# A change to a kernel

A Trainium2 kernel in raw Bass. Each change is traced through the code before it is run; then its result is given, and at the end why.

## The inputs

From the reference program:

~~~python
D_MODEL = 1024
BATCH = 1
SEQ = 256
DEPTH = 1
MEM_TOKENS = 256
EPS = 1e-6
MLA_HEADS = 8
MLA_NOPE = 64
MLA_ROPE = 32
MLA_V = 64
MLA_Q_RANK = 256
MLA_KV_RANK = 128
ROPE_BASE = 10000.0
Q_BLOCK = 128
HY_WIDTH = D_MODEL - MLA_HEADS * MLA_V
HY_ORDER = 2
HY_DIRS = 2
HY_BANDS = 16
HY_EMB = 1 + 2 * HY_BANDS
HY_FFN = 64
HY_TARGET = 1e-2
HY_FAST_PCT = 0.3
HY_SLOW_PCT = 1.5
OFF_Q = 0
OFF_KV = OFF_Q + MLA_Q_RANK
OFF_KR = OFF_KV + MLA_KV_RANK
OFF_HY = OFF_KR + MLA_ROPE
IN_COLS = OFF_HY + 3 * HY_WIDTH
MEM_HEADS = 4
MEM_HEAD_DIM = D_MODEL // MEM_HEADS
N_GROUPS = 4
EXPERTS_PER_GROUP = 8
TOP_K_IN_GROUP = 2
D_EXPERT = 256
D_MIX = D_MODEL
D_LRU = D_MIX // 2
D_ATTN = D_MIX - D_LRU
N_LRU_BLOCKS = 8
LRU_BLOCK = D_LRU // N_LRU_BLOCKS
CONV_WIDTH = 4
LRU_C = 8.0
N_HEADS = 8
HEAD_DIM = D_ATTN // N_HEADS
MOBA_BLOCK = 256
MOBA_TOPK = 3
Q_CHUNK = 32
REL_BUCKETS = 32
REL_MAX_DIST = 128
N_EXPERTS = N_GROUPS * EXPERTS_PER_GROUP
EXPERT_TOPK = 2
MOE_ROWS = 128
N_MOD = 6
def setup_inputs(seed=0):
    out = dict(first_inputs(seed))
    for name, value in second_inputs(seed + 1).items():
        if name != "x":
            out[name + "_2"] = value
    return out
def setup_inputs(seed=0):
    import zlib
    import numpy as np
    out = dict(_drawn_inputs(seed))
    spreads = {}
    factors = {'q_norm_g': 2.975,
     'hy_freq': 5.737,
     'attn_out_g': 3.166,
     'hy_out_g': 2.954,
     'cross_norm_g': 8.0,
     'mem_norm_g': 5.685,
     'ffn_norm_g': 3.702,
     'b_route_group': 7.656,
     'b_route_expert': 4.25,
     'final_norm_g': 20.798,
     'b_ada_2': 3.617,
     'conv_b_2': 8.0,
     'w_gate_a_2': 3.259,
     'b_gate_a_2': 64.0,
     'b_gate_x_2': 23.312,
     'rel_bias_2': 2.814,
     'norm_lru_g_2': 94.589,
     'norm_attn_g_2': 79.118,
     'ln1_b_2': 2.69,
     'b_router_group_2': 38.42,
     'b_router_expert_2': 60.756,
     'ln2_b_2': 2.76}
    for name, (base, spread) in spreads.items():
        noise = np.random.default_rng([zlib.crc32(name.encode()), seed]).standard_normal(out[name].shape)
        drawn = base * np.exp(spread * noise) if base else spread * noise
        out[name] = __import__('jax').numpy.asarray(drawn.astype(out[name].dtype))
    for name, factor in factors.items():
        out[name] = (out[name] * factor).astype(out[name].dtype)
    return out
~~~

## The kernel

This version passes the check below. Parts that the changes do not touch are left out, as marked.

~~~python
from contextlib import ExitStack
import concourse.bass as bass
import numpy as np
from concourse import mybir
F32 = mybir.dt.float32
F32R = mybir.dt.float32r
I32 = mybir.dt.int32
ALU = mybir.AluOpType
ACT = mybir.ActivationFunctionType
AXX = mybir.AxisListType.X
P = 128
S = 256
D = 1024
KD = D // P
TT = S // P
H1, NOPE, ROPE, VD = 8, 64, 32, 64
# ... lines 17 to 21 left out
XH, XHD = 4, 256
# ... lines 23 to 25 left out
NPAIR = 2 * S
WIN = 64
SORTED = NPAIR + WIN
# ... lines 29 to 59 left out
def _tables():
# ... lines 61 to 85 left out
    scale = (NOPE + ROPE) ** -0.5
# ... lines 87 to 89 left out
    th = 2 * np.pi * tt * ff / (2 * S)
# ... lines 91 to 117 left out
UNITS = [("filt", 2048 + 2048 + 512 + 256 + 256 + 64 + 64), ("lat", KD * LAT), ("hy0", KD * HW), ("hy1", KD * HW), ("hy2", KD * HW),
         ("mla", 2 * H1 * P + H1 * NOPE + H1 * VD)] \
    + [(f"ada{i}", 4096) for i in range(6)] \
# ... lines 121 to 127 stand in the diff
GU = 2 * KD * FE
FEAT = S + 2 * FFN
STAGES = [("f1", 1), ("f2", 1), ("f3_0", 4), ("hT", 4), ("sp0", 5), ("f3_1", 4), ("lat", 2), ("sp1", 5),
# ... lines 131 to 133 left out
for _h in range(H1):
# ... lines 135 to 142 left out
for _h in range(XH):
    STAGES += ([(f"ada{6 + _h}", 1)] if _h < 2 else []) + [(f"xT{_h}", 1)] \
        + ([(f"adac{6 + _h}", 1)] if _h < 2 else []) + ([(f"xs{_h + 2}", 1)] if _h + 2 < XH else []) + [(f"xv{_h}", 1)]
STAGES += [("mo", 4)]
def _moe_stages(b):
    ada = [[(f"ada{i}", 1), (f"adac{i}", 1)] if b == 1 else [] for i in (8, 9)]
    return [(f"rT{b}", 4), (f"rt{b}", 1)] + ada[0] + [(f"cnt{b}", 1)] + ada[1] + [("bias", 1)] * (b == 1) + [(f"gx{b}", 8), (f"swT{b}", 2)] \
        + [("g2r", 2)] * (b == 2) + [(f"yTa{b}", 4), (f"sct{b}", 4), (f"yTb{b}", 4)]
# ... lines 151 to 162 stand in the diff
for _name, _w, *_at in STAGES:
    for _j in range(_w):
# ... lines 165 to 169 left out
for _s, _st in (("mk", "mk"), ("mv", "mv"), ("wo", "wo"), ("mq", "mq"), ("mo", "mo")):
    LAST.update({f"{_s}0": (_st, 1), f"{_s}1": (_st, 3)})
LAST.update({f"ada{_i}": (f"adac{_i}", 0) for _i in range(12)})
# ... lines 173 to 185 stand in the diff
    n = 0
    for name, w in order:
        if name == tag:
            return n + (w if t is None else t + 1)
        n += w
    raise KeyError(tag)
def two_blocks(nc, A, out):
    ctx = ExitStack()
    with ctx:
        def sb(name, shape, dt=F32):
            return ctx.enter_context(nc.sbuf_tensor(name, shape, dt))
        made = {}
        def sem(name):
            if name not in made:
                made[name] = ctx.enter_context(nc.semaphore(name))
            return made[name]
        tab = sb("tab", [P, NTAB])
# ... lines 203 to 209 stand in the diff
        biasr, zero32 = [keep[:, 0:36], keep[:, 36:72]], keep[:, 72:104]
        mod = sb("mod", [P, 48])
        cm = sb("cm", [P, KD, 32])
# ... lines 213 to 226 left out
        HT = three(HTf[:, :], KD)
        XN = three(XNf[:, :], TT)
# ... lines 229 to 231 left out
            return col[0:rows, COL_AT[name] + k:COL_AT[name] + k + w]
        ident, ones, stack = T("ident"), T("ones"), T("stack")
# ... lines 234 to 240 stand in the diff
            return arena[:, at:at + n]
        dft = area(0, 2048)
# ... lines 243 to 268 left out
        low_x, low_m = three(XNf[:, :], KD), three(area(12288, 2048), KD)
# ... lines 270 to 280 left out
        xn_high = three(area(KD * SORTED + NPAIR, 2048), TT)
        xn_low = three(area(KD * SORTED + NPAIR + 2048, 2048), TT)
        ytok_low = three(area(at + 1536, NPAIR // P * D), NPAIR // P)
        diag2, g2row = three(HTf[:, 0:1024], KD), HTf[:, 1024:2048]
# ... lines 285 to 291 left out
        xc, rg, ig, aa, th, hh, gy, sq = [three(area(3072 + 1024 * i, 1024), 4) for i in range(8)]
        diag1 = three(area(10240, 1024), KD)
# ... lines 294 to 296 left out
        score = area(15872, 384)
# ... lines 298 to 302 left out
        def take(pe, stage, j=0):
            b, use = place(stage, j)
            assert use == taken[b], (stage, j, taken)
            taken[b] += 1
            if use:
                pe.wait_ge(sem(f"bank_free{b}"), use)
            return bank[b]
        def full(last, stage, j=0):
            last.then_inc(sem(f"bank_full{place(stage, j)[0]}"), 1)
        def got(eng, stage, j=0):
            b, use = place(stage, j)
            eng.wait_ge(sem(f"bank_full{b}"), use + 1)
            return bank[b]
        def free(last, stage, j=0):
            last.then_inc(sem(f"bank_free{place(stage, j)[0]}"), 1)
        def ready(eng, stage, j=0):
            b, use = place(stage, j)
            eng.wait_ge(sem(f"bank_free{b}"), use + 1)
# ... lines 321 to 342 left out
        def R(ap):
            return bass.AP(rounded[ap.tensor.name], ap.offset, ap.ap)
# ... lines 345 to 351 left out
        def high(act, name, chunks):
            arrived(act, name)
            for c in chunks:
                if c >= 2:
                    if name in ("wp0", "wp1") and c == 3:
                        got(act, f"wpa{name[2]}", 1)
                    else:
                        act.wait_ge(sem("w_used"), 2 * SPLIT.index(name) + c - 1 - (name == "wp1"))
                w, h = part_at(name, c)
                nc.scalar.activation(R(h), w, ACT.Copy).then_inc(sem("w_high"), 1)
        def low(dve, name, chunks):
            for c in chunks:
                dve.wait_ge(sem("w_high"), chunks_to(name, c))
                w, h = part_at(name, c)
                nc.vector.tensor_tensor(R(w), w, R(h), ALU.subtract).then_inc(sem("w_low"), 1)
# ... lines 367 to 375 left out
        nmax, rsum, rinv = three(stat(16), H1), three(stat(16), H1), three(stat(16), H1)
        xmax, xsum, xinv = three(stat(8), XH), three(stat(8), XH), three(stat(8), XH)
        amax, asum, ainv = three(stat(16), H1), three(stat(16), H1), three(stat(16), H1)
        bn_ = [[stat(12) for _ in range(TT)] for _ in range(4)]
        mv_ = [three(stat(4), TT) for _ in range(4)]
# ... lines 381 to 386 stand in the diff
        L = three(route(72), TT)
        gmx, gex, gsum, pgrp = route(2), three(route(8), TT), route(2), route(2)
# ... lines 389 to 453 left out
        def _(pe):
# ... lines 455 to 458 left out
                    pe.wait_ge(sem("normed"), upto(NORMS, ready_sem, t))
# ... lines 460 to 464 left out
            def banks_of(stage):
                return [(stage, j) for j in range(4)]
# ... lines 467 to 499 left out
            def channel_chunk(stage, u, name, c, ps, x, x_low, src):
                ready(pe, *src[c])
                pe.wait_ge(sem("w_low"), chunks_to(name, c))
                wl, wh = part_at(name, c)
                for a in range(2):
                    k = 2 * c + a
                    for i in range(4):
                        o = slice(i * P, (i + 1) * P)
                        last = three_pass(ps[i // 2][:, (i % 2) * S:(i % 2 + 1) * S],
                                          ((wh[:, a, o], wl[:, a, o]), (x[:, k, :], x_low[:, k, :])),
                                          k == 0 and i % 2 == 0, k == KD - 1 and i % 2 == 1)
                        if k == KD - 1 and i % 2:
                            full(last, stage, 2 * u + i // 2)
                if c < 2:
                    last.then_inc(sem("w_used"), 1)
# ... lines 515 to 677 left out
                        pe.wait_ge(sem("normed"), upto(NORMS, "ao_n" if j < 2 else "z_n", t))
# ... lines 679 to 740 left out
                pe.wait_ge(sem("xn_low"), TT * b)
# ... lines 742 to 878 left out
            def gate_row(stage, dg, ready_sem):
                pe.wait_ge(sem(ready_sem), 1)
                for j in range(2):
                    ps = take(pe, stage, j)
                    full(mm(ps[:, :], ones, dg[:, 4 * j:4 * j + 4, :].rearrange("p a b -> p (a b)"),
                            start=True, stop=True), stage, j)
# ... lines 885 to 909 left out
            def first_scores(c):
                if c == 1:
                    all_ready("aq", 2)
# ... lines 913 to 918 stand in the diff
                    wp_ps[u] = [take(pe, f"wpa{u}", t) for t in range(TT)]
                pe.wait_ge(sem("w_low"), chunks_to(f"wp{u}", c))
                wl, wh = part_at(f"wp{u}", c)
                for a in range(2):
                    i = 2 * c + a
                    for t in range(TT):
                        tok = slice(t * P, (t + 1) * P)
                        last = three_pass(wp_ps[u][t][:, :], ((loT[:, i, tok], lo_low[:, i, tok]), (wh[:, a, :], wl[:, a, :])),
                                          i == 0, i == 3)
                        if i == 3:
                            full(last, f"wpa{u}", t)
                if c == 0:
                    last.then_inc(sem("w_used"), 1)
# ... lines 932 to 943 left out
            def token_sums(stage, src):
                ps = take(pe, stage)
                for t in range(TT):
# ... lines 947 to 969 stand in the diff
                for c in range(3):
                    last = tr(ps[:, c * P:(c + 1) * P], prob2[:, h % 2, c * P:(c + 1) * P], ident)
                full(last, f"aT{h}")
                if h + 2 < H1:
# ... lines 974 to 984 left out
                if h % 2:
# ... lines 986 to 992 stand in the diff
            token_sums("ass", th)
# ... lines 994 to 998 left out
        def _(act):
            A_ = nc.scalar.activation
            steps = [0]
            def link(ins):
                steps[0] += 1
                ins.then_inc(sem("act_step"), 1)
                act.wait_ge(sem("act_step"), steps[0])
            squared = [0]
            def square(junk_, src, total):
# ... lines 1008 to 1010 left out
                A_(junk_, src, ACT.Square, accum_out=total).then_inc(sem("squares"), 1)
# ... lines 1012 to 1029 left out
            A_(mod[:, 0:8], C("c_2", 0, 8), ACT.Silu).then_inc(sem("silu_c"), 1)
# ... lines 1031 to 1042 left out
            def hyena_conv(third):
                if third:
                    got(act, f"hyT{third - 1}", 1)
                for j in range(2):
                    ps = got(act, f"hy{third}", j)
                    for a in range(2):
                        i = 4 * third + 2 * j + a
                        A_(conv_t[:, 2 * j + a, :], ps[:, a * S:(a + 1) * S], ACT.Identity,
                           scale=C("hy_conv_w", 12 + i), bias=C("hy_conv_b", i)).then_inc(sem("mid_tap"), 1)
# ... lines 1052 to 1060 left out
            def high_evac(stage, dst, n, scale, bias=None):
                for j in range(n):
                    ps = got(act, stage, j)
                    for a in range(2):
                        k = 2 * j + a
                        src = ps[:, a * S:(a + 1) * S]
                        if scale is None:
                            last = A_(R(dst[:, k, :]), src, ACT.Copy)
                        elif bias is None:
                            last = A_(R(dst[:, k, :]), src, ACT.Copy, scale=scale(k))
                        else:
                            last = A_(R(dst[:, k, :]), src, ACT.Identity, scale=scale(k), bias=bias(k))
                    last.then_inc(sem("x_high"), 1)
# ... lines 1074 to 1117 left out
            for h in range(H1):
# ... lines 1119 to 1124 left out
                for t in range(TT):
                    last = A_(prob[:, h % 2, t, :], ps[:, t * S:(t + 1) * S], ACT.Exp, bias=nmax[:, h, t:t + 1],
                              accum_out=rsum[:, h, t:t + 1])
# ... lines 1128 to 1166 left out
                A_(R(oT[:, 2 * h:2 * h + 2, :]), three(ps[:, :], 2), ACT.Copy).then_inc(sem("x_high"), 1)
            for h in range(XH):
# ... lines 1169 to 1172 left out
                for t in range(TT):
                    last = A_(prob[:, h % 2, t, :], ps[:, t * S:(t + 1) * S], ACT.Exp, bias=xmax[:, h, t:t + 1],
                              scale=float(XHD ** -0.5), accum_out=xsum[:, h, t:t + 1])
# ... lines 1176 to 1193 left out
            def moe(b):
# ... lines 1195 to 1202 left out
                    A_(R(xn_high[:, t, :]), XN[:, t, :], ACT.Copy).then_inc(sem("xn_high"), 1)
# ... lines 1204 to 1222 left out
                for j in range(2):
                    ps = got(act, f"swT{b}", j)
                    for a in range(2):
                        last = A_(spare[:, 2 * j + a, :], ps[:, a * S:(a + 1) * S], ACT.Copy,
                                  accum_out=pair_w[:, 2 * j + a:2 * j + a + 1])
                    last.then_inc(sem("x_high"), 1)
# ... lines 1229 to 1259 left out
                with act.If(n > 0):
                    with act.Fori(0, n) as j:
                        act.wait_ge(sem(f"extra_gu{b}"), j + 1)
                        A_(gu_sb, gu_bank[:, :], ACT.Copy).then_inc(sem(f"extra_gs{b}"), 1)
# ... lines 1264 to 1266 left out
                        A_(d_sb[:, 0:512], d_bank[0][:, :], ACT.Copy).then_inc(sem(f"extra_d{b}"), 1)
                if b == 1:
                    link(A_(dev_f, ones[:, 0:TT], ACT.Sqrt))
                for j in range(8):
                    ps = got(act, (f"yTa{b}", f"yTb{b}")[j // 4], j % 4)
                    A_(R(ytok[:, j // 2, (j % 2) * 512:(j % 2 + 1) * 512]), ps[:, :], ACT.Copy,
                       scale=pair_w[:, j // 2:j // 2 + 1]).then_inc(sem("x_high"), 1)
            moe(1)
            def deviation(t):
                act.wait_ge(sem("moments"), t + 1)
                ready(act, "sct1", 2 * t + 1)
                A_(dev_u[:, t:t + 1], mv_[0][:, t, 1:2], ACT.Sqrt, bias=eps_f[:, t:t + 1]).then_inc(sem("dev"), 1)
# ... lines 1279 to 1287 left out
            A_(dev_f, eps_f, ACT.Sqrt, scale=float(1 / (EPS2 * ALPHA ** 2))).then_inc(sem("dev"), 1)
            act.wait_ge(sem("bias_out"), 16)
            for o, nk in ((0, S), (S, P)):
# ... lines 1291 to 1297 stand in the diff
            high(act, "win2", (0, 1))
            for j in range(2):
                ps = got(act, "xl", j)
                for a in range(2):
                    i = 2 * j + a
                    A_(xc[:, i, :], ps[:, a * S:(a + 1) * S], ACT.Identity, scale=C("conv_w_2", 12 + i),
                       bias=C("conv_b_2", i)).then_inc(sem("last_tap"), 1)
# ... lines 1305 to 1316 left out
            for i in range(4):
                A_(th[:, i, :], rg[:, i, :], ACT.Tanh, scale=sp8[:, i:i + 1])
            high(act, "win3", (3,))
# ... lines 1320 to 1329 stand in the diff
                    got(act, f"aT{h - 2}")
                A_(prob2[:, h % 2, 0:P], score[:, 0:P], ACT.Exp, bias=amax[:, h, 0:1],
                   accum_out=asum[:, h, 0:1]).then_inc(sem("a_prob"), 1)
                A_(prob2[:, h % 2, P:P + S], score[:, P:P + S], ACT.Exp, bias=amax[:, h, 1:2],
                   accum_out=asum[:, h, 1:2]).then_inc(sem("a_prob"), 1)
            def attention_out(i):
                ps = got(act, f"ap{i}")
                if i == 0:
                    act.wait_ge(sem("lru_in"), 1)
# ... lines 1339 to 1381 stand in the diff
        def _(dve):
            V = nc.vector
            steps = [0]
            def link(ins):
                steps[0] += 1
                ins.then_inc(sem("dve_step"), 1)
                dve.wait_ge(sem("dve_step"), steps[0])
# ... lines 1389 to 1392 left out
            def normalised(tag, src, dst, rstd, done):
                dve.wait_ge(sem("roots"), upto(ROOTS, tag))
                for t in range(TT):
                    V.tensor_scalar(dst(t), src(t), rstd[:, t:t + 1], None, ALU.mult).then_inc(sem("normed"), 1)
                norm_done(done)
            def moments_of(i, t):
                link(V.bn_stats(bn_[i][t][:, 0:6], X[:, t, 0:512]))
                link(V.bn_stats(bn_[i][t][:, 6:12], X[:, t, 512:1024]))
                V.bn_aggr(mv_[i][:, t, :], bn_[i][t][:, :].rearrange("p (a b) -> p a b", a=2)).then_inc(sem("moments"), 1)
            def moments(i):
# ... lines 1403 to 1417 left out
            x_highs = [0]
            def low_evac(stage, hi, dst, n, scale, bias=None, early=True):
# ... lines 1420 to 1424 left out
                    dve.wait_ge(sem("x_high"), x_highs[0])
# ... lines 1426 to 1528 left out
            dve.wait_ge(sem("roots"), upto(ROOTS, "lkv"))
# ... lines 1530 to 1634 left out
            def x_out(h):
                ps = got(dve, f"xv{h}")
                x_highs[0] += 1
                dve.wait_ge(sem("x_high"), x_highs[0])
# ... lines 1639 to 1664 left out
            def moe(b):
                if b == 1:
                    normalised("r", lambda t: X[:, t, :], lambda t: XN[:, t, :], rstd_r, "xn_r1")
                    gain, shift = (lambda k: C("ffn_norm_g", k)), None
# ... lines 1669 to 1674 stand in the diff
                lg = three(ps[:, 0:128], TT)[:, :, 0:G + NE]
                free(V.tensor_tensor(L, lg, biasr[b - 1].unsqueeze(1).broadcast_to([P, TT, G + NE]), ALU.add), f"rt{b}")
# ... lines 1677 to 1693 left out
                V.tensor_tensor(m2, i2, m1, ALU.subtract).then_inc(sem("e_diff"), 1)
# ... lines 1695 to 1727 left out
                if b == 1:
                    modulation(9)
# ... lines 1730 to 1735 stand in the diff
                        last = V.tensor_scalar(xsT[:, k, 0:NPAIR], ps[:, :], gain(k), None, ALU.mult)
# ... lines 1737 to 1739 left out
                for j in range(2):
                    ps = got(dve, f"swT{b}", j)
                    x_highs[0] += 1
                    dve.wait_ge(sem("x_high"), x_highs[0])
# ... lines 1744 to 1854 left out
                for j in range(8):
# ... lines 1856 to 1858 left out
                    dve.wait_ge(sem("x_high"), x_highs[0])
# ... lines 1860 to 1864 left out
            def gained(j):
                ps = got(dve, "sct1", j)
                if j % 2 == 0:
                    dve.wait_ge(sem("squares"), upto(SQUARES, "f", j))
                cols = slice((j % 2) * 512, (j % 2 + 1) * 512)
                V.tensor_tensor(X[:, j // 2, cols], ps[:, :], ROW[:, cols], ALU.mult).then_inc(sem("f_gain"), 1)
            def gained_moments(t):
                dve.wait_ge(sem("f_gain"), 2 * t + 2)
                moments_of(0, t)
                dve.wait_ge(sem("squares"), upto(SQUARES, "f", 2 * t + 1))
# ... lines 1875 to 1879 left out
            def block2_start(t):
                dve.wait_ge(sem("dev"), t + 1)
                link(V.reciprocal(rstd_n[0][:, t:t + 1], dev_u[:, t:t + 1]))
                V.tensor_scalar(XN[:, t, :], X[:, t, :], mv_[0][:, t, 0:1], rstd_n[0][:, t:t + 1],
                                ALU.subtract, ALU.mult).then_inc(sem("normed"), 1)
# ... lines 1885 to 1892 left out
            block2_start(1)
# ... lines 1894 to 1902 stand in the diff
            dve.wait_ge(sem("dev"), TT + 1)
            V.reciprocal(scale_f, dev_f)
            low(dve, "win0", (2, 3))
            low(dve, "win2", (0, 1))
# ... lines 1907 to 1927 left out
            low(dve, "win3", (2, 3))
            dve.wait_ge(sem("decay"), 1)
            for j in range(2):
# ... lines 1931 to 1941 stand in the diff
                return bass.AP(ap.tensor, ap.offset + step * (n - 1), [*ap.ap[:-1], [-step, n]])
            def a_max(h):
                ps = got(dve, f"as{h}")
                if h >= 1:
                    dve.wait_ge(sem("a_prob"), TT * h)
# ... lines 1947 to 1955 stand in the diff
                for t, cols in enumerate((slice(0, P), slice(P, P + S))):
                    p = prob2[:, h % 2, cols]
                    V.tensor_scalar(p, p, ainv[:, h, t:t + 1], None, ALU.mult).then_inc(sem("a_norm"), 1)
            def attention_low(i):
                ps = got(dve, f"ap{i}")
                x_highs[0] += 1
                dve.wait_ge(sem("x_high"), x_highs[0])
# ... lines 1963 to 1965 left out
            def wp_lru(u):
                cols = slice(u * 512, (u + 1) * 512)
                for t in range(TT):
                    ps = got(dve, f"wpa{u}", t)
                    link(V.scalar_tensor_tensor(out=mix[t], in0=ps[:, :], scalar=rstd_a[:, 2 + t:3 + t],
                                                in1=g1row[:, cols], op0=ALU.mult, op1=ALU.mult))
                    x = X[:, t, cols]
                    free(V.scalar_tensor_tensor(out=x, in0=x, scalar=scale_f[:, t:t + 1], in1=mix[t], op0=ALU.mult, op1=ALU.add),
                         f"wpa{u}", t)
                for t in range(TT):
                    ready(dve, f"wpa{u}", t)
            def wp_attention(t):
                for u in range(2):
# ... lines 1979 to 1982 left out
                    free(V.tensor_tensor(X[:, t, cols], X[:, t, cols], mix[u], ALU.add), f"wpb{t}", u)
# ... lines 1984 to 1999 stand in the diff
                    dve.wait_ge(sem("a_even"), h // 2)
# ... lines 2001 to 2063 stand in the diff
                    before(t)
                    moments_of(i, t)
                    dve.wait_ge(sem("rows"), rows)
                    dve.wait_ge(sem("moments"), MOMENTS.index((i, t)) + 1)
                    link(V.scalar_tensor_tensor(out=X[:, t, :], in0=X[:, t, :], scalar=mv_[i][:, t, 0:1],
                                                in1=ROW[:, 0:1024], op0=ALU.subtract, op1=ALU.mult))
                dve.wait_ge(sem("roots"), upto(ROOTS, f"ln{i}"))
# ... lines 2071 to 2090 left out
        def _(pool):
            G_ = nc.gpsimd
            steps = [0]
            def link(ins):
                steps[0] += 1
                ins.then_inc(sem("pool_step"), 1)
                pool.wait_ge(sem("pool_step"), steps[0])
            order = []
            def rooted(tag):
                order.append(tag)
                assert tuple(order) == tuple(n for n, _ in ROOTS[:len(order)])
                pool.wait_ge(sem("roots"), len(order))
            def root(waits, sums, out_, width, eps, done):
                for s in waits:
                    pool.wait_ge(sem("squares"), upto(SQUARES, s))
                link(G_.tensor_scalar(out_, sums, 1.0 / width, eps, ALU.mult, ALU.add))
                G_.tensor_tensor(out_, out_, half_neg[:, 0:out_.shape[1]], ALU.pow).then_inc(sem("roots"), 1)
                rooted(done)
# ... lines 2109 to 2113 left out
            G_.memset(h2[64:65, :], 1.0).then_inc(sem("h2_one"), 1)
            pool.wait_ge(sem("h2_one"), 1)
            for n, m in enumerate((krb[:, :, :], cm[:, :, :], zero32)):
                G_.memset(m, 0.0).then_inc(sem("zeros"), 1)
# ... lines 2118 to 2127 left out
            for n in range(ORDER):
# ... lines 2129 to 2134 left out
                for t in range(TT):
                    G_.tensor_tensor(skip_z[:, t, :], Z[:, t, :], skip[:, n, :], ALU.mult).then_inc(sem("skip_z"), 1)
                    pool.wait_ge(sem("skip_z"), TT * n + t + 1)
            root(["ao"], ssq_o[:, 0:2], rstd_o[:, 0:2], HW, EPS1, "ao")
            root(["m"], ssq_m, rstd_m, D, EPS1, "m")
            root(["z"], ssq_o[:, 2:4], rstd_o[:, 2:4], HW, EPS1, "z")
            root(["c"], ssq_c, rstd_c, D, EPS1, "c")
            for j in range(2):
# ... lines 2143 to 2155 stand in the diff
            G_.memset(relb[BUCKETS:BUCKETS + 1, :], NEG).then_inc(sem("mask_row"), 1)
            pool.wait_ge(sem("mask_row"), 1)
            pool.wait_ge(sem("moments"), TT)
# ... lines 2159 to 2161 left out
            broadcast_row(ROW[:, 0:1024], "ln1_g_2", D, "rows")
            broadcast_row(ROW[:, 1024:2048], "ln1_b_2", D, "rows")
            ready(pool, "lss")
            root([], ssq_a[:, 2:4], rstd_a[:, 2:4], HW, EPS2, "lru")
            def ln_root(i):
                pool.wait_ge(sem("moments"), TT * (i + 1))
                link(G_.tensor_scalar(rstd_n[i], mv_[i][:, :, 1], EPS2, 1.0, ALU.add, ALU.mult))
                G_.tensor_tensor(rstd_n[i], rstd_n[i], half_neg[:, 0:2], ALU.pow).then_inc(sem("roots"), 1)
                rooted(f"ln{i}")
# ... lines 2171 to 2181 stand in the diff
                pool.dma_start(out[t * P:(t + 1) * P, :], X[:, t, :]).then_inc(sem("stored"), 16)
            pool.wait_ge(sem("stored"), 16 * TT)
# ... lines 2184 to 2257 left out
~~~

## The check

Each version is built for the chip and then run in the instruction-level simulator with its race detector on. The run must end, and the outputs must be finite and agree with the reference within bounds. A version can fail by a data race, a semaphore race, a deadlock, NaN or inf, wrong values, a read of memory that it has not written, or a refusal by the build. The simulator fills memory that was never written with NaN and refuses most reads of bytes that still belong to an earlier tile.

## Change 1, to the kernel above

~~~diff
--- before.py
+++ after.py
@@ -121,7 +121,7 @@
     + [(n, 4096) for n in ("mk0", "mk1", "mv0", "mv1", "wo0", "wo1", "mq0", "mq1", "ada6", "ada7", "mo0", "mo1",
                            "ada8", "ada9")]
 UNITS1 = len(UNITS)
-UNITS2 = [(n, 4096) for n in ("win0", "ada10", "ada11", "win2", "win3", "win4", "win1", "wp0", "wp1")]
+UNITS2 = [(n, 4096) for n in ("win0", "ada10", "ada11", "win2", "win3", "win1", "win4", "wp0", "wp1")]
 PLACE = {n: i for i, (n, _) in enumerate(UNITS)}
 MOE_AT = [UNITS1, UNITS1 + NE + len(UNITS2)]
 PLACE.update({n: UNITS1 + NE + i for i, (n, _) in enumerate(UNITS2)})
@@ -151,12 +151,11 @@
 STAGES += _moe_stages(1)
 STAGES += [("ada10", 1), ("ada11", 1)]
 STAGES += [("uT", 4), ("xl", 2), ("adac10", 1), ("adac11", 1), ("aq", 2), ("ga", 2), ("gx", 2), ("ak", 2)]
-STAGES += [("av", 2, (6, 7)), ("as0", 1, (0,)), ("as1", 1, (1,))]
+STAGES += [("yl", 2, (6, 7)), ("av", 2, (4, 5)), ("as0", 1, (0,)), ("as1", 1, (1,))]
 for _h in range(H1):
     STAGES += [(f"aT{_h}", 1, (2,))] + ([(f"as{_h + 2}", 1, (_h % 2,))] if _h + 2 < H1 else [])
-    STAGES += {0: [("yl", 2, (6, 7))], 4: [("g1r", 2, (6, 7))], 5: [("wpa0", 2, (6, 7))],
-               6: [("lss", 1, (4,))], 7: [("wpa1", 2, (4, 5))]}.get(_h, [])
-    STAGES += [(f"ap{_h // 2}", 1, (3,))] if _h % 2 == 0 else []
+    STAGES += {2: [("g1r", 2, (6, 7))], 4: [("wpa0", 2, (6, 7))], 6: [("lss", 1, (0,)), ("wpa1", 2, (4, 5))]}.get(_h, [])
+    STAGES += [(f"ap{_h // 2}", 1, ((3, 4, 5, 3)[_h // 2],))] if _h % 2 == 0 else []
 STAGES += [("wpb0", 2, (0, 1)), ("ass", 1, (3,)), ("wpb1", 2, (2, 6))]
 STAGES += _moe_stages(2)
 PLACE_AT, _n, _used = {}, 0, [0] * 8
@@ -173,13 +172,14 @@
 LAST.update({f"win{_i}": (_st, 1) for _i, _st in enumerate(("xl", "yl", "aq", "ak", "av"))})
 LAST.update({"wp0": ("wpb1", 0), "wp1": ("wpb1", 1)})
 SPLIT = ["lat", "hy0", "hy1", "hy2", "mk0", "mk1", "mv0", "mv1", "wo0", "wo1", "mq0", "mq1", "mo0", "mo1",
-         "win0", "win2", "win3", "win4", "win1", "wp0", "wp1"]
+         "win0", "win2", "win3", "win1", "win4", "wp0", "wp1"]
 CHUNKS = KD // 2
-PARTS = [(_s, _c) for _s in SPLIT[:-2] for _c in range(CHUNKS)] \
+PARTS = [(_s, _c) for _s in SPLIT[:-4] for _c in range(CHUNKS)] \
+    + [("win1", 0), ("win1", 1), *(("win4", _c) for _c in range(CHUNKS)), ("win1", 2), ("win1", 3)] \
     + [(_s, _c) for _c0 in (0, 2) for _s in ("wp0", "wp1") for _c in (_c0, _c0 + 1)]
 SQUARES = [("x", 2), ("l", 4), ("ao", 2), ("m", 2), ("z", 2), ("c", 2), ("r", 2), ("f", 4)]
 ROOTS = [(_t, 1) for _t in ("x", "lq", "lkv", "ao", "m", "z", "c", "r", "lru", "ln3")]
-MOMENTS = [(0, 0), (0, 1), (1, 0), (2, 0), (1, 1), (2, 1), (3, 0), (3, 1)]
+MOMENTS = [(0, 0), (0, 1), (1, 0), (1, 1), (2, 1), (3, 0), (3, 1)]
 DEVS = [(0, 0), (0, 1), "f", "a", (1, 0), (2, 0), (1, 1), (2, 1)]
 NORMS = [(_t, 2) for _t in ("xn_x", "ao_n", "xn_m", "z_n", "xn_c", "xn_r1", "xn_u", "xn_r2")]
 def upto(order, tag, t=None):
@@ -203,7 +203,7 @@
         col = sb("col", [P, NCOL])
         X = sb("X", [P, TT, D])
         ROW = sb("ROW", [P, TT * D])
-        st = sb("st", [P, 344])
+        st = sb("st", [P, 352])
         tabi = sb("tabi", [1, 64], I32)
         wr = sb("wr", [P, 2, KD * (G + NE)])
         keep = sb("keep", [P, 2 * (G + NE) + NE])
@@ -234,7 +234,7 @@
         used = {"st": 0, "route": 0}
         def stat(n):
             used["st"] += n
-            assert used["st"] <= 344
+            assert used["st"] <= 352
             return st[:, used["st"] - n:used["st"]]
         def area(at, n):
             assert at + n <= AR
@@ -381,6 +381,7 @@
         rstd_n = [stat(2) for _ in range(4)]
         ssq_a, rstd_a, dev_a, eps_a, eps_2, idle = [stat(n) for n in (4, 4, 2, 2, 1, 1)]
         dev_n = [None, stat(2), stat(2)]
+        sum_z, mean_z, ssq_z = stat(1), stat(1), stat(1)
         sp_l, sp8 = stat(28), stat(4)
         sp8n = stat(4)
         half_neg = stat(4)
@@ -913,6 +914,9 @@
                     all_ready("ak", 2)
                     a_scores(0)
                     a_scores(1)
+            yl_ps = [take(pe, "yl", i) for i in range(2)]
+            for c in range(2):
+                channel_chunk("yl", 0, "win1", c, yl_ps, HT, low_x, banks_of("uT"))
             token_out("av", ["win4"], HT, low_x, banks_of("uT"), between=first_scores)
             def wp_lru(u, c):
                 if c == 0:
@@ -947,23 +951,23 @@
                     for i in range(4):
                         last = mm(ps[:, t:t + 1], src[:, i, t * P:(t + 1) * P], ones[:, 0:1], start=i == 0, stop=i == 3)
                 full(last, stage)
-            wp_ps, yl_ps = {}, []
+            wp_ps = {}
             def beside(h):
-                if h < CHUNKS:
-                    if h == 0:
-                        yl_ps.extend(take(pe, "yl", i) for i in range(2))
-                    channel_chunk("yl", 0, "win1", h, yl_ps, HT, low_x, banks_of("uT"))
+                if h < 2:
+                    channel_chunk("yl", 0, "win1", 2 + h, yl_ps, HT, low_x, banks_of("uT"))
+                elif h == 2:
+                    gate_row("g1r", diag1, "diag1")
                 elif h == 4:
-                    gate_row("g1r", diag1, "diag1")
-                elif h == 5:
                     pe.wait_ge(sem("lo_low"), 1)
                     wp_lru(0, 0)
+                elif h == 5:
+                    wp_lru(0, 1)
                 elif h == 6:
-                    wp_lru(0, 1)
                     pe.wait_ge(sem("squared"), 6)
                     token_sums("lss", sq)
-                else:
                     wp_lru(1, 0)
+                elif h == 7:
+                    wp_lru(1, 1)
             for h in range(H1):
                 pe.wait_ge(sem("a_norm"), TT * (h + 1))
                 ps = take(pe, f"aT{h}")
@@ -986,7 +990,6 @@
                     full(last, f"ap{h // 2}")
                 else:
                     last.then_inc(sem("a_even"), 1)
-            wp_lru(1, 1)
             wp_attention(0, 0)
             pe.wait_ge(sem("squared"), 8)
             ready(pe, "ap3")
@@ -1291,7 +1294,14 @@
                 act.dma_start(BT[:, :, o:o + nk], bass.AP(bias_rows.tensor, P, [[1, P], [2 * S, H1], [1, nk]])
                               ).then_inc(sem("bias_in"), 16)
             act.wait_ge(sem("mod"), 1)
-            high_evac("uT", HT, 4, lambda k: mod[:, 8 + k:9 + k], lambda k: mod[:, k:k + 1])
+            for j in range(4):
+                ps = got(act, "uT", j)
+                for a in range(2):
+                    k = 2 * j + a
+                    src = ps[:, a * S:(a + 1) * S]
+                    A_(low_x[:, k, :], src, ACT.Identity, scale=mod[:, 8 + k:9 + k], bias=mod[:, k:k + 1])
+                    last = A_(R(HT[:, k, :]), src, ACT.Identity, scale=mod[:, 8 + k:9 + k], bias=mod[:, k:k + 1])
+                last.then_inc(sem("x_high"), 1)
             ada_evac(10)
             ada_evac(11)
             high(act, "win0", (2, 3))
@@ -1320,10 +1330,10 @@
             for i in range(4):
                 last = A_(aa[:, i, :], rg[:, i, :], ACT.Exp, scale=sp8n[:, i:i + 1])
             last.then_inc(sem("decay"), 1)
-            high(act, "win4", (0, 1))
+            high(act, "win1", (0, 1))
             act.wait_ge(sem("mult2"), 1)
             A_(th[:, :, :], th[:, :, :], ACT.Sqrt).then_inc(sem("mult"), 1)
-            high(act, "win4", (2, 3))
+            high(act, "win4", (0, 1, 2))
             def a_exp(h):
                 act.wait_ge(sem("a_max"), h + 1)
                 if h >= 2:
@@ -1339,43 +1349,54 @@
                 A_(th[:, i, :], ps[:, 0:S], ACT.Square).then_inc(sem("squared"), 1)
                 A_(R(aoT[:, i, :]), ps[:, 0:S], ACT.Copy, scale=C("norm_attn_g_2", i)).then_inc(sem("x_high"), 1)
             a_exp(0)
-            high(act, "win1", (0, 1))
+            high(act, "win4", (3,))
             a_exp(1)
+            high(act, "win1", (2, 3))
             copies("av", [V2[:, t, :] for t in range(TT)])
             for h in range(H1):
                 if h + 2 < H1:
                     a_exp(h + 2)
-                if h in (1, 2):
-                    high(act, "win1", (h + 1,))
-                if h == 3:
-                    high(act, "wp0", (0, 1))
-                if h in (2, 4, 6):
-                    attention_out(h // 2 - 1)
-                if h == 4:
+                if h == 2:
                     for j in range(2):
                         ps = got(act, "yl", j)
                         free(A_(gy[:, 2 * j:2 * j + 2, :], three(ps[:, :], 2), ACT.Gelu_apprx_tanh), "yl", j)
-                    high(act, "wp1", (0, 1))
+                if h in (2, 4, 6):
+                    attention_out(h // 2 - 1)
+                if h == 2:
+                    high(act, "wp0", (0, 1))
+                if h == 3:
                     copies("g1r", [g1row[:, 0:512], g1row[:, 512:1024]])
                     act.wait_ge(sem("lru_out"), 1)
                     for i in range(4):
                         A_(R(loT[:, i, :]), hh[:, i, :], ACT.Copy, scale=C("norm_lru_g_2", i)).then_inc(sem("lo_g"), 1)
                     for i in range(4):
                         A_(sq[:, i, :], hh[:, i, :], ACT.Square).then_inc(sem("squared"), 1)
+                if h == 4:
+                    high(act, "wp1", (0, 1))
+                if h == 5:
+                    high(act, "wp0", (2,))
                 if h == 6:
-                    high(act, "wp0", (2,))
-                if h == 7:
                     high(act, "wp0", (3,))
                     act.wait_ge(sem("zeros"), 1)
                     link(A_(idle, eps_2, ACT.Sqrt))
+                if h == 7:
+                    high(act, "wp1", (2,))
             attention_out(3)
-            high(act, "wp1", (2, 3))
+            high(act, "wp1", (3,))
             ready(act, "ass")
             A_(dev_a, eps_a, ACT.Sqrt).then_inc(sem("dev"), 1)
-            for t in range(TT):
-                for i in (1, 2):
-                    act.wait_ge(sem("moments"), MOMENTS.index((i, t)) + 1)
-                    A_(dev_n[i][:, t:t + 1], mv_[i][:, t, 1:2], ACT.Sqrt, bias=eps_2).then_inc(sem("dev"), 1)
+            def deviation_of(i, t):
+                act.wait_ge(sem("moments"), MOMENTS.index((i, t)) + 1)
+                A_(dev_n[i][:, t:t + 1], mv_[i][:, t, 1:2], ACT.Sqrt, bias=eps_2).then_inc(sem("dev"), 1)
+            junk2 = area(14336, 1024)
+            deviation_of(1, 0)
+            act.wait_ge(sem("x_mid"), 1)
+            link(A_(junk2, X[:, 0, :], ACT.Copy, accum_out=sum_z))
+            link(A_(mean_z, sum_z, ACT.Copy, scale=-1.0 / D))
+            link(A_(junk2, X[:, 0, :], ACT.Square, bias=mean_z, accum_out=ssq_z))
+            A_(dev_n[2][:, 0:1], ssq_z, ACT.Sqrt, scale=1.0 / D, bias=eps_2).then_inc(sem("dev"), 1)
+            deviation_of(1, 1)
+            deviation_of(2, 1)
             link(A_(idle, eps_2, ACT.Exp))
             moe(2)
         @block.vector
@@ -1669,6 +1690,10 @@
                 else:
                     gain, shift = (lambda k: mod[:, 32 + k:33 + k]), (lambda k: mod[:, 24 + k:25 + k])
                 channel_evac(f"rT{b}", HT, 4, gain, shift)
+                for t in range(TT):
+                    dve.wait_ge(sem("xn_high"), TT * (b - 1) + t + 1)
+                    V.tensor_tensor(R(xn_low[:, t, :]), XN[:, t, :], R(xn_high[:, t, :]), ALU.subtract
+                                    ).then_inc(sem("xn_low"), 1)
                 ps = got(dve, f"rt{b}")
                 dve.wait_ge(sem("bias_r"), 32)
                 dve.wait_ge(sem("zeros"), 3)
@@ -1730,6 +1755,9 @@
                     ready(dve, "adac9")
                     link(V.tensor_scalar(mod[:, 8:16], mod[:, 8:16], 1.0, None, ALU.add))
                     V.tensor_scalar(mod[:, 32:40], mod[:, 32:40], 1.0, None, ALU.add).then_inc(sem("mod"), 1)
+                if b == 2:
+                    V.tensor_tensor(diag2, ident.unsqueeze(1).broadcast_to([P, KD, P]),
+                                    mod[:, 40:48].unsqueeze(2).broadcast_to([P, KD, P]), ALU.mult).then_inc(sem("diag2"), 1)
                 for k in range(1, KD, 2):
                     ps = got(dve, f"gx{b}", k)
                     if shift is None:
@@ -1894,9 +1922,13 @@
             norm_done("xn_u")
             low(dve, "win0", (0,))
             idb = ident.unsqueeze(1).broadcast_to([P, KD, P])
-            for js in ((0,), (1, 2, 3)):
-                low_evac("uT", HT, low_x, js, lambda k: mod[:, 8 + k:9 + k], lambda k: mod[:, k:k + 1])
-                if js == (0,):
+            for j in range(4):
+                x_highs[0] += 1
+                dve.wait_ge(sem("x_high"), x_highs[0])
+                for k in (2 * j, 2 * j + 1):
+                    last = V.tensor_tensor(R(low_x[:, k, :]), low_x[:, k, :], R(HT[:, k, :]), ALU.subtract)
+                free(last, "uT", j)
+                if j == 0:
                     low(dve, "win0", (1,))
             V.tensor_tensor(diag1, idb, mod[:, 16:24].unsqueeze(2).broadcast_to([P, KD, P]), ALU.mult
                             ).then_inc(sem("diag1"), 1)
@@ -1931,11 +1963,17 @@
                 ready(dve, "gx", j)
             link(V.tensor_tensor(hh, aa, aa, ALU.mult))
             V.scalar_tensor_tensor(out=th, in0=hh, scalar=1.0, in1=th, op0=ALU.add, op1=ALU.mult).then_inc(sem("mult2"), 1)
-            low(dve, "win4", (0, 1))
+            low(dve, "win1", (0, 1))
             channel_evac("ak", K2, 2, None, even=0)
             channel_evac("ak", K2, 2, None, even=1)
             link(V.tensor_tensor(ig, ig, xc, ALU.mult))
-            low(dve, "win4", (2, 3))
+            low(dve, "win4", (0, 1))
+            dve.wait_ge(sem("mult"), 1)
+            V.tensor_tensor(ig, ig, th, ALU.mult).then_inc(sem("lru_in"), 1)
+            dve.wait_ge(sem("lru_in"), 1)
+            for i in range(4):
+                V.tensor_tensor_scan(hh[:, i, :], aa[:, i, :], ig[:, i, :], 0.0, ALU.mult, ALU.add).then_inc(sem("scanned"), 1)
+            low(dve, "win4", (2,))
             dve.wait_ge(sem("bias_in"), 32)
             def backwards(ap):
                 step, n = ap.ap[-1]
@@ -1947,9 +1985,9 @@
                 free(V.scalar_tensor_tensor(out=score, in0=ps[:, 0:P + S], scalar=0.125, in1=backwards(BT[:, h, :]),
                                             op0=ALU.mult, op1=ALU.add), f"as{h}")
                 ready(dve, f"as{h}")
-                link(V.reduce_max(amax[:, h, 0:1], score[:, 0:P], AXX))
-                link(V.reduce_max(amax[:, h, 1:2], score[:, P:P + S], AXX))
-                V.tensor_scalar(amax[:, h, :], amax[:, h, :], -1.0, None, ALU.mult).then_inc(sem("a_max"), 1)
+                V.tensor_reduce(out=amax[:, h, 0:1], in_=score[:, 0:P], axis=AXX, op=ALU.max, negate=True)
+                V.tensor_reduce(out=amax[:, h, 1:2], in_=score[:, P:P + S], axis=AXX, op=ALU.max, negate=True
+                                ).then_inc(sem("a_max"), 1)
             def a_norm(h):
                 dve.wait_ge(sem("a_prob"), TT * (h + 1))
                 link(V.reciprocal(ainv[:, h, :], asum[:, h, :]))
@@ -1984,16 +2022,11 @@
                 for u in range(2):
                     ready(dve, f"wpb{t}", u)
             a_max(0)
-            low(dve, "win1", (0,))
+            low(dve, "win4", (3,))
             a_norm(0)
             a_max(1)
-            low(dve, "win1", (1,))
-            dve.wait_ge(sem("mult"), 1)
-            V.tensor_tensor(ig, ig, th, ALU.mult).then_inc(sem("lru_in"), 1)
-            dve.wait_ge(sem("lru_in"), 1)
+            low(dve, "win1", (2, 3))
             a_norm(1)
-            for i in range(4):
-                V.tensor_tensor_scan(hh[:, i, :], aa[:, i, :], ig[:, i, :], 0.0, ALU.mult, ALU.add).then_inc(sem("scanned"), 1)
             for h in range(H1):
                 ps = got(dve, f"aT{h}")
                 if h >= 2 and h % 2 == 0:
@@ -2001,63 +2034,66 @@
                 elif h >= 2:
                     got(dve, f"ap{h // 2 - 1}")
                 free(V.tensor_copy(probT2[:, h % 2, :], ps[:, 0:3 * P]), f"aT{h}")
+                if 1 <= h and h + 1 < H1:
+                    a_norm(h + 1)
                 if h + 2 < H1:
                     a_max(h + 2)
-                if h in (1, 2):
-                    low(dve, "win1", (h + 1,))
                 if h in (2, 4, 6):
                     attention_low(h // 2 - 1)
+                if h == 2:
+                    for j in range(2):
+                        ready(dve, "yl", j)
+                    dve.wait_ge(sem("scanned"), 4)
+                    V.tensor_tensor(hh, hh, gy, ALU.mult).then_inc(sem("lru_out"), 1)
                 if h == 3:
                     low(dve, "wp0", (0, 1))
-                if 1 <= h and h + 1 < H1:
-                    a_norm(h + 1)
-                if h == 4:
-                    dve.wait_ge(sem("scanned"), 4)
-                    for j in range(2):
-                        ready(dve, "yl", j)
-                    V.tensor_tensor(hh, hh, gy, ALU.mult).then_inc(sem("lru_out"), 1)
-                    low(dve, "wp1", (0, 1))
                     dve.wait_ge(sem("lo_g"), 4)
                     for i in range(4):
                         last = V.scalar_tensor_tensor(out=R(lo_low[:, i, :]), in0=hh[:, i, :], scalar=C("norm_lru_g_2", i),
                                                       in1=R(loT[:, i, :]), op0=ALU.mult, op1=ALU.subtract)
                     last.then_inc(sem("lo_low"), 1)
+                if h == 4:
+                    low(dve, "wp1", (0, 1))
+                if h == 5:
+                    low(dve, "wp0", (2,))
                 if h == 6:
-                    low(dve, "wp0", (2,))
+                    low(dve, "wp0", (3,))
                 if h == 7:
-                    low(dve, "wp0", (3,))
                     ps = got(dve, "lss")
                     free(V.tensor_copy(ssq_a[:, 2:4], ps[:, 0:2]), "lss")
+                    low(dve, "wp1", (2,))
+                    dve.wait_ge(sem("roots"), upto(ROOTS, "lru"))
+                    wp_lru(0)
             attention_low(3)
-            low(dve, "wp1", (2, 3))
-            dve.wait_ge(sem("roots"), upto(ROOTS, "lru"))
-            wp_lru(0)
+            low(dve, "wp1", (3,))
             ps = got(dve, "ass")
             free(V.tensor_scalar(eps_a, ps[:, 0:TT], 1.0 / HW, EPS2, ALU.mult, ALU.add), "ass")
             wp_lru(1)
             dve.wait_ge(sem("dev"), DEVS.index("a") + 1)
             link(V.reciprocal(rstd_a[:, 0:2], dev_a))
-            def mid_norms(t):
-                def root(i):
-                    dve.wait_ge(sem("dev"), DEVS.index((i, t)) + 1)
-                    link(V.reciprocal(rstd_n[i][:, t:t + 1], dev_n[i][:, t:t + 1]))
+            def root(i, t):
+                dve.wait_ge(sem("dev"), DEVS.index((i, t)) + 1)
+                link(V.reciprocal(rstd_n[i][:, t:t + 1], dev_n[i][:, t:t + 1]))
+            def mid_norm(t):
                 moments_of(1, t)
                 dve.wait_ge(sem("rows"), 48)
                 dve.wait_ge(sem("moments"), MOMENTS.index((1, t)) + 1)
                 link(V.scalar_tensor_tensor(out=X[:, t, :], in0=X[:, t, :], scalar=mv_[1][:, t, 0:1],
                                             in1=ROW[:, 0:1024], op0=ALU.subtract, op1=ALU.mult))
-                root(1)
+                root(1, t)
                 V.scalar_tensor_tensor(out=X[:, t, :], in0=X[:, t, :], scalar=rstd_n[1][:, t:t + 1],
                                        in1=ROW[:, 1024:2048], op0=ALU.mult, op1=ALU.add).then_inc(sem("x_mid"), 1)
                 dve.wait_ge(sem("x_mid"), t + 1)
-                moments_of(2, t)
-                root(2)
-                dve.wait_ge(sem("moments"), MOMENTS.index((2, t)) + 1)
-                V.tensor_scalar(XN[:, t, :], X[:, t, :], mv_[2][:, t, 0:1], rstd_n[2][:, t:t + 1],
-                                ALU.subtract, ALU.mult).then_inc(sem("normed"), 1)
             for t in range(TT):
                 wp_attention(t)
-                mid_norms(t)
+                mid_norm(t)
+            root(2, 0)
+            V.tensor_scalar(XN[:, 0, :], X[:, 0, :], mean_z, rstd_n[2][:, 0:1], ALU.add, ALU.mult).then_inc(sem("normed"), 1)
+            moments_of(2, 1)
+            root(2, 1)
+            dve.wait_ge(sem("moments"), MOMENTS.index((2, 1)) + 1)
+            V.tensor_scalar(XN[:, 1, :], X[:, 1, :], mv_[2][:, 1, 0:1], rstd_n[2][:, 1:2],
+                            ALU.subtract, ALU.mult).then_inc(sem("normed"), 1)
             norm_done("xn_r2")
             def full_layer_norm(i, rows, done, before=lambda t: None):
                 for t in range(TT):
@@ -2143,13 +2179,6 @@
                 ready(pool, "mixT", j)
             broadcast_row(ROW[:, 0:1024], "final_norm_g", D, "rows")
             root(["r"], ssq_r, rstd_r, D, EPS1, "r")
-            def low_tokens(b):
-                for t in range(TT):
-                    pool.wait_ge(sem("xn_high"), TT * (b - 1) + t + 1)
-                    G_.tensor_tensor(R(xn_low[:, t, :]), XN[:, t, :], R(xn_high[:, t, :]), ALU.subtract
-                                     ).then_inc(sem("xn_low"), 1)
-                    pool.wait_ge(sem("xn_low"), TT * (b - 1) + t + 1)
-            low_tokens(1)
             got(pool, "rt1")
             pool.dma_start(oneh, A["onehot"]).then_inc(sem("onehot"), 16)
             pool.dma_start(relb[0:BUCKETS, :], A["rel_bias_2"]).then_inc(sem("onehot"), 16)
@@ -2171,11 +2200,6 @@
             pool.wait_ge(sem("x_mid"), TT)
             broadcast_row(ROW[:, 0:1024], "ln2_g_2", D, "rows")
             broadcast_row(ROW[:, 1024:2048], "ln2_b_2", D, "rows")
-            low_tokens(2)
-            got(pool, "rt2")
-            G_.tensor_tensor(diag2, ident.unsqueeze(1).broadcast_to([P, KD, P]),
-                             mod[:, 40:48].unsqueeze(2).broadcast_to([P, KD, P]), ALU.mult).then_inc(sem("diag2"), 1)
-            pool.wait_ge(sem("diag2"), 1)
             ln_root(3)
             for t in range(TT):
                 pool.wait_ge(sem("x_end"), t + 1)
~~~

### Trace

1. Hunks in order.
 - `UNITS2`, `SPLIT`, `PARTS`: win1 moves ahead of win4.
 - `STAGES`: yl on banks 6, 7 before av (4, 5); g1r, wpa0, lss, wpa1 and the ap banks move.
 - `MOMENTS`: loses `(2, 0)`, from 8 entries to 7.
 - `st` grows from 344 to 352 columns; new `sum_z, mean_z, ssq_z`.
 - PE: yl chunks 0, 1 before av; `beside` remapped; trailing `wp_lru(1, 1)` removed.
 - ACT: uT evacuated twice (`low_x`, HT); the order of `high` calls; head-loop jobs; statistics of (2, 0) moved to ACT with `junk2`.
 - DVE: `xn_low` and `diag2` taken from Pool; uT subtraction; earlier scan; `a_max` by negated reductions; head-loop jobs; `mid_norm`, `root`.
 - Pool: `low_tokens` and the diag2 block removed.

2. Weight chunks. `PARTS` is now win1 0,1; win4 0–3; win1 2,3; wp0 0,1; wp1 0,1; wp0 2,3; wp1 2,3. ACT issues win1 (0,1), win4 (0,1,2), win4 (3), win1 (2,3), and DVE lows follow that order. For c≥2 the wait is `2 * SPLIT.index(name) + c - 1 - (name == "wp1")`. win1 has index 17, so 35 and 36, which are the yl chunks 0 and 1. win4 has index 18, so c=2 waits for 37, the first av chunk. Could ACT block there before `a_exp(0)` for ever? That av chunk needs `low(dve, "win4", (0, 1))`, which precedes every DVE wait on `a_exp`. It also needs yl chunks 0 and 1, whose lows come earlier still. No cycle.

3. wp chunks: wp0 c=2 waits for 39, wp_lru(0,0) at `beside(4)`; wp1 c=2 waits for 40, wp_lru(1,0) at `beside(6)`. ACT asks for them at h=5 and h=7. wp0 c=3 waits for wpa0 full, given by `wp_lru(0, 1)` at `beside(5)`, whose low was made at DVE h=3. All are earlier work.

4. Banks. 6, 7: yl, g1r, wpa0, then wpb1's second half on 6. 4, 5: av, then ap1 on 4, ap2 on 5, then wpa1. 0: as0, as2, as4, as6, lss, wpb0. The g1r take at `beside(2)` waits for ACT's Gelu at h=2, behind `a_exp(4)`. Its scores as4 come from the block printed just after `full(last, f"aT{h}")`. The exact position of `beside` is left out, but the stage list names as4 before g1r, which makes that order on the PE likely.

5. uT. ACT increments `x_high` four times; DVE adds one per j and subtracts the rounded HT from the full value. `low_x` lies over XNf, which the uT transposes read. j=0 fills XNf columns 0–511, which token tile 0 holds for k=0..3. Whether those transposes all precede uT bank 0's full mark rests on the left-out transpose loop, so nothing is concluded.

6. `a_max`: two reductions, with the increment on the second only. They write separate columns, and neither reads the other. Can ACT see the first column late? The Trainium skill's TensorE page calls ScalarE and VectorE queues strict FIFO, and the printed `last = A_(aa...)` loop followed by `last.then_inc` relies on the same completion. The score input is closed by `ready(dve, f"as{h}")`, its reuse by `a_prob` at TT*h. The -1 factor is supplied by `negate=True`.

7. LRU on DVE: `mult` is incremented by ACT's Sqrt before `high(act, "win4", ...)`, so DVE's new place cannot wait on something behind it. The product with gy at h=2 waits for yl freed and `scanned` 4. `lo_low` at h=3 waits for `lo_g` 4, produced by ACT at h=3 after g1r; PE waits for it at `beside(4)`. sq shares 10240..11264 with diag1; sq is written after `copies("g1r", ...)`, so the matmuls reading diag1 have ended.

8. Middle norm. ACT order of `dev`: a, (1,0), (2,0), (1,1), (2,1), equal to `DEVS`. ACT waits for `x_mid` 1, sums X[:,0], scales by -1/D, squares with that bias, and takes the root of ssq/D + eps: variance and negative mean. DVE uses `ALU.add` with `mean_z`, the right sign, after `root(2, 0)`. ACT's links order its chain. `junk2` covers 14336..15360; its other tenants are left out.

9. MoE moves. DVE `xn_low` waits for each `xn_high`; `diag2` follows DVE's own got of rt2, which replaces Pool's. Legal SBUF operands.

10. Now the count of `moments`. Every `moments_of` ends in `bn_aggr(...).then_inc(sem("moments"), 1)`. Block 2: (0,0), (0,1) make 2; `mid_norm(0)`, `mid_norm(1)` make 4; `moments_of(2, 1)` makes 5; `full_layer_norm(3)` adds two, 7. The removed call is `moments_of(2, t)` at t=0. The old list of 8 put (3,1) at 8; the new one puts it at 7, as DVE's `MOMENTS.index((i, t)) + 1` expects.

11. Do other waiters follow the list? ACT's `deviation_of` does. Pool's does not: `pool.wait_ge(sem("moments"), TT * (i + 1))` in `ln_root`, outside the diff. `ln_root(3)` needs 2*4 = 8. Could an eighth increment arrive? After (3,1) DVE stops at `dve.wait_ge(sem("roots"), upto(ROOTS, f"ln{i}"))`, and that `roots` increment comes from `ln_root(3)` itself, after the wait. The semaphore stays at 7, Pool waits for 8, DVE waits for Pool, and no store is issued.

12. Does Pool get that far? Its preceding wait, `x_mid` at TT, is met: `x_mid` gets two increments.

13. Weighing: the Pool wait for 8 against 7 increments holds on every schedule. The overlays in steps 5 and 8 are only undecided. The forecast is a hang in the last layer norm, Pool waiting for an eighth increment and DVE waiting for Pool.

Verdict before the run: it deadlocks (chance of passing: 3 in 100).

### Result

The version deadlocked.

~~~text
DeadlockException: Deadlock detected!
simulate(): machine quiescent with 9 timeline(s) still parked — deadlock:
  The program has branches, so an instruction said to be still to come may never run.
  Core 0: PL is stuck at I-8099 (TensorScalarPtr, kernel.py:2197): moments (Sem225) is 7 and must be >= 8. Everything found on this core that adds to it has run; DVE I-7993 (BNStatsAggregate, kernel.py:1422) is the last in program order.
  Core 0: PE is stuck at I-8116 (EventSemaphore, just after kernel.py:869): barrier_Pool_Activation_PE_DVE_SP_release (Sem97) is 0 and must be >= 1. PL I-8123 (EventSemaphore) would add 4, but comes 8 instructions after I-8099, where PL is stuck.
  Core 0: SP is stuck at I-8108 (UnconditionalBranch): stored (Sem131) is 0 and must be >= 32. PL I-8104 (DMACopy, kernel.py:2206) would add 16, but comes 3 instructions after I-8099, where PL is stuck; 1 more instruction would add to it.
  Core 0: ACT is stuck at I-8114 (EventSemaphore, just after kernel.py:1275): barrier_Pool_Activation_PE_DVE_SP_release (Sem97) is 0 and must be >= 1. PL I-8123 (EventSemaphore) would add 4, but comes 8 instructions after I-8099, where PL is stuck.
  Core 0: DVE is stuck at I-7999 (TensorScalarPtr, kernel.py:2108): roots (Sem246) is 9 and must be >= 10. PL I-8101 (TensorTensor, kerne
~~~

## Trying a fix

Step 11 found it: `moments` is 7 against PL's `TT * (i + 1)` = 8 in `ln_root(3)`, and DVE's `roots` 9 of 10 follows. The wait must come from `MOMENTS`, as DVE's and ACT's do; restoring the removed statistics would undo the change.

~~~diff
--- before.py
+++ after.py
@@ -2194,5 +2194,5 @@
             root([], ssq_a[:, 2:4], rstd_a[:, 2:4], HW, EPS2, "lru")
             def ln_root(i):
-                pool.wait_ge(sem("moments"), TT * (i + 1))
+                pool.wait_ge(sem("moments"), MOMENTS.index((i, TT - 1)) + 1)
                 link(G_.tensor_scalar(rstd_n[i], mv_[i][:, :, 1], EPS2, 1.0, ALU.add, ALU.mult))
                 G_.tensor_tensor(rstd_n[i], rstd_n[i], half_neg[:, 0:2], ALU.pow).then_inc(sem("roots"), 1)
~~~

`MOMENTS.index((3, 1)) + 1` is 7, which only the last aggregation reaches, so Pool reads both columns of `mv_[3]` complete, gives `roots` its tenth increment and DVE goes on to the stores. No space or semaphore is added. The remaining risk is a fault that the hang hid, such as wrong values at the final comparison. The run had already reached the last layer norm, which favours a pass. Chance of passing: 85 in 100.

The patched version passed the check.

The run confirms that a threshold of 7 ends the hang and that the outputs agree; the patched version was not run on a chip. The patch cures the fault and gives up nothing of the change. "as DVE's and ACT's do" is too wide: ACT's `deviation` waits for `t + 1`, still right because (0, 0) and (0, 1) stay first. The stores are Pool's, not DVE's.

## Why change 1 failed

Before the change the list had eight entries, two for each layer norm and with those of norm 3 last, so the closed form happened to equal the position of the final increment. The deciding rule comes from the code: a wait for a count that no remaining increment can reach never ends. A chip would hang too; the Trainium skill's page on debugging hangs lists unsatisfiable semaphore waits as a cause. Not run there.

The trace in hindsight. The forecast was right. Step 11 decided it, with the count of step 10, and the message bears out the hang that step 11 describes.

Step 5 on the overlay of `low_x` on XNf and step 8 on the tenants of `junk2` were left undecided because the lines are left out. Step 4 also leans on the left-out place of `beside`. The patched version carries those same lines and met no failure in the simulator. That settles these doubts for the check, and nothing about a chip.

To carry over. When a producer is removed from an ordered list of semaphore increments, look through the unchanged code for waits that compute their threshold by a formula such as `TT * (i + 1)` instead of from the list, and recount each against the new position of the increment that it stands for.
